# A change to a kernel

A Trainium2 kernel in Tile. Each change is traced through the code before it is run; then its result is given, and at the end why.

## The inputs

From the reference program:

~~~python
D_MODEL = 1024
BATCH = 1
SEQ = 512
DEPTH = 2
GRID_W = 64
CTX_LEN = 256
N_MIXERS = 3
N_MOD = 6
NORM_EPS = 1e-6
D_RNN = D_MODEL
RG_BLOCKS = 8
RG_BW = D_RNN // RG_BLOCKS
CONV_W = 4
RG_C = 8.0
HEAD_DIM = 128
N_Q_HEADS = D_MODEL // HEAD_DIM
N_KV_HEADS = 2
GQA_GROUP = N_Q_HEADS // N_KV_HEADS
Q_BLOCK = 128
ROPE_THETA = 10000.0
AXIS_DIM = HEAD_DIM // 2
N_FREQ = AXIS_DIM // 2
CHUNK = 128
D_CM = 2 * D_MODEL
CM_GROUPS = 8
CM_GW = D_CM // CM_GROUPS
N_GROUPS = 4
EXPERTS_PER_GROUP = 8
N_EXPERTS = N_GROUPS * EXPERTS_PER_GROUP
TOP_K = 2
D_EXPERT = 512
MOE_BLOCK = 128
kernel_name = "hybrid_rglru_gqa_gmlp_hmoe_prefix_dit"
~~~

The reference program's inputs, by name, type and shape:

~~~text
x: float32 [1, 512, 1024]
c: float32 [1, 1024]
ctx: float32 [1, 256, 1024]
c_ctx: float32 [1024]
ada_w: float32 [2, 1024, 6144]
ada_b: float32 [2, 6144]
norm_mix_g: float32 [2, 1024]
norm_ffn_g: float32 [2, 1024]
rg_w_in: float32 [1, 1024, 2048]
rg_conv_w: float32 [1, 4, 1024]
rg_conv_b: float32 [1, 1024]
rg_wa: float32 [1, 2, 8, 128, 128]
rg_ba: float32 [1, 2, 1024]
rg_wi: float32 [1, 2, 8, 128, 128]
rg_bi: float32 [1, 2, 1024]
rg_lambda: float32 [1, 2, 1024]
rg_w_out: float32 [1, 1024, 1024]
at_w_qkv: float32 [1, 1024, 1536]
at_q_g: float32 [1, 128]
at_k_g: float32 [1, 128]
at_w_o: float32 [1, 1024, 1024]
cm_w_in: float32 [0, 1024, 4096]
cm_ln_g: float32 [0, 2048]
cm_ln_b: float32 [0, 2048]
cm_w_s: float32 [0, 8, 128, 128]
cm_b_s: float32 [0, 8, 128]
cm_w_out: float32 [0, 2048, 1024]
moe_w_group: float32 [2, 1024, 4]
moe_b_group: float32 [2, 4]
moe_w_router: float32 [2, 1024, 4, 8]
moe_b_router: float32 [2, 4, 8]
moe_w_gate: float32 [2, 32, 1024, 512]
moe_w_up: float32 [2, 32, 1024, 512]
moe_w_down: float32 [2, 32, 512, 1024]
~~~

## The kernel

This version passes the check below. Parts that the changes do not touch are left out, as marked.

~~~python
from contextlib import ExitStack
import numpy as np
import concourse.bass as bass
import concourse.tile as tile
from concourse import mybir
from concourse.masks import make_identity
from concourse._compat import with_exitstack
F32 = mybir.dt.float32
FR = mybir.dt.float32r
BF = mybir.dt.bfloat16
I32 = mybir.dt.int32
AF = mybir.ActivationFunctionType
OP = mybir.AluOpType
AX = mybir.AxisListType
ET = mybir.EngineType
PSUM = bass.MemoryType.PSUM
DRAM = bass.MemoryType.DRAM
P = 128
D = 1024
KD = D // P
SEQ = 512
CTX = 256
TL = SEQ + 2 + CTX
C0 = SEQ + 2
NT0 = (SEQ + CTX) // P
NLAT = SEQ // P
EPS = 1e-6
GRID_W = 64
HD = 128
NEXP = 32
NG = 4
EPG = 8
DE = 512
SLOT = 64
# ... lines 35 to 37 left out
RE = (6, 8)
AT = 6
AT0 = 3
IDLE = 10
PLACE = 3
PICK = 10
# ... lines 44 to 50 stand in the diff
def plan(l):
    parts = [[(p[0] == "*", int(p.strip("*"))) for p in g.split("+")] for g in ORDER[l].split()]
    assert all(sum(m for _, m in g) == P for g in parts)
    f = len(FIXED[l])
# ... lines 55 to 60 stand in the diff
    for g in parts:
        b = []
        for star, m in g:
            if star:
                b.append((f, row, m))
                row += m
# ... lines 67 to 69 left out
            else:
                b.append((left[m].pop(0), 0, m))
        out.append(b)
    assert all(r < f for r, _, _ in out[0])
    return out, size
TOK0 = SEQ + CTX
MAXB = TOK0 // SLOT
class Stream:
# ... lines 78 to 91 left out
    def fill(self, limit=1000):
        while self.next < len(self.todo) and limit > 0 and (not self.hold or self.next < self.hold[0]):
            i = next((i for i in reversed(range(len(self.free))) if self.free[i] > 0 and self.next < self.pools[i][2]), None)
            if i is None:
# ... lines 96 to 103 left out
    def take(self):
        if not self.out:
            self.fill(1)
        t, i = self.out.pop(0)
        return t, i
    def done(self, i):
        self.free[i] += 1
        self.fill()
@with_exitstack
def hybrid_kernel(ctx: ExitStack, tc: tile.TileContext, A, out):
    nc = tc.nc
    ctx.enter_context(tc.manual_schedule())
    V, SC, PE, GP, SY = nc.vector, nc.scalar, nc.tensor, nc.gpsimd, nc.sync
# ... lines 117 to 133 left out
    def load_gu(t, l, e, c):
        w = (A["moe_w_gate"], A["moe_w_up"])[c % 2]
        k0 = c // 2 * 4
        src = w[l, e] if isinstance(e, int) else w[l, bass.ds(e, 1)].rearrange("o d f -> (o d) f")
        SY.dma_start(t.rearrange("p (k f) -> p k f", k=4), src.rearrange("(p k) f -> p k f", k=8)[:, k0:k0 + 4, :])
    def load_dn(t, l, e, c):
        w = A["moe_w_down"]
        src = w[l, e] if isinstance(e, int) else w[l, bass.ds(e, 1)].rearrange("o d f -> (o d) f")
        SY.dma_start(t.rearrange("p (k f) -> p k f", k=2),
                     src.rearrange("(p k) f -> p k f", k=4)[:, 2 * c:2 * c + 2, :])
    def load_dn_half(t, l, e, h):
        w = A["moe_w_down"]
        src = w[l, e] if isinstance(e, int) else w[l, bass.ds(e, 1)].rearrange("o d f -> (o d) f")
# ... lines 147 to 166 left out
    for i in range(4):
        if i:
            S.put(ada_loader(*ada_in_mix[i - 1], 4))
        S.put(cols_loader(A["rg_w_in"][0], D + i * 256, 256, 0, 8))
# ... lines 171 to 177 left out
    for c in range(4):
        S.put(cols_loader(A["rg_w_out"][0], 0, D, c * 2, 2))
# ... lines 180 to 182 left out
    for c, n in ((2, 3), (1, 4), (1, 1), (0, 4), (1, 3), (1, 1)):
        for _ in range(c):
            S.put(qkv.pop(0))
        for _ in range(n):
            S.put(adas.pop(0))
    for c in range(4):
        S.put(cols_loader(A["at_w_o"][0], 0, D, c * 2, 2))
    stream_moe(1)
    cp = ctx.enter_context(tc.tile_pool(name="cp", bufs=1, side="left"))
    dr = ctx.enter_context(tc.tile_pool(name="dr", bufs=1, space=DRAM))
# ... lines 193 to 199 left out
    xin = [yf[:, t * D:(t + 1) * D] for t in range(NT0)]
    for t in range(NT0):
        SC.dma_start(xin[t], A["x"][0, t * P:(t + 1) * P, :] if t < NLAT else A["ctx"][0, (t - NLAT) * P:(t - NLAT + 1) * P, :])
# ... lines 203 to 213 left out
    S.fill()
    ident = cp.tile([P, P], F32, name="ident")
    make_identity(nc, ident)
    iof = cp.tile([P, TOK0], F32, name="iof")
    GP.iota(iof, pattern=[[1, TOK0]], base=0, channel_multiplier=0, allow_small_or_imprecise_dtypes=True)
    bonus = cp.tile([P, 2, NEXP], F32, name="bonus")
    GP.memset(bonus, 0.0)
    for l in range(2):
        for i, e in enumerate(FIXED[l]):
            GP.memset(bonus[:, l, e:e + 1], 8192.0 / 2 ** i)
    caps = []
    for l in range(2):
        c_ = cp.tile([P, NEXP], F32, name=f"caps{l}")
        cap = plans[l][1]
        a = 0
        while a < NEXP:
# ... lines 230 to 232 left out
            GP.memset(c_[:, a:b], float(cap[a]))
            a = b
        caps.append(c_)
    rnk = cp.tile([P, EPG], F32, name="rnk")
    GP.iota(rnk, pattern=[[-1, EPG]], base=EPG, channel_multiplier=0, allow_small_or_imprecise_dtypes=True)
    pid = cp.tile([P, 1], F32, name="pid")
    GP.iota(pid, pattern=[[0, 1]], base=0, channel_multiplier=1, allow_small_or_imprecise_dtypes=True)
    ones = cp.tile([P, P], BF, name="ones")
    GP.memset(ones, 1.0)
    tri = cp.tile([P, P], BF, name="tri")
    V.tensor_scalar(tri, iof[:, 0:P], pid, None, op0=OP.is_gt)
    bonc = cp.tile([NEXP, 2], F32, name="bonc")
    V.memset(bonc, 0.0)
    bon1 = cp.tile([NEXP, 1], F32, name="bon1")
    for l in range(2):
        for i, e in enumerate(FIXED[l]):
            V.tensor_scalar(bon1, pid[0:NEXP], float(e), 8192.0 / 2 ** i, op0=OP.is_equal, op1=OP.mult)
            V.tensor_add(bonc[:, l:l + 1], bonc[:, l:l + 1], bon1)
    iofc = cp.tile([P, NEXP], F32, name="iofc")
# ... lines 252 to 257 stand in the diff
    modc = {}
    colc = {}
    csil = small[0:16, 2 * P:3 * P]
    SC.activation(csil, cin, AF.Tanh, scale=0.5)
    V.scalar_tensor_tensor(csil, csil, 1.0, cin, op0=OP.add, op1=OP.mult)
    V.tensor_scalar(csil, csil, 0.5, None, op0=OP.mult)
    cl = cp.tile([P, KD, 32], F32, name="cl")
    GP.memset(cl, 0.0)
    prc = cp.tile([P, 88], F32, name="prc")
# ... lines 267 to 286 left out
    def ada_end(l, u, ps, bt, gt, tr):
        row = bt
        V.tensor_add(row, ps, bt)
        if gt is not None:
            a, b = (64, 128) if u == 0 else (0, 64)
            V.scalar_tensor_tensor(row[a:b, :], row[a:b, :], 1.0, gt[a:b, :], op0=OP.add, op1=OP.mult)
        if u:
            d = dr.tile([P, 512], F32, name=f"modd{l}{u}")
            GP.dma_start(d, row)
            mod_dram[l, u] = d
        def columns():
            tp = tr()
            for c in range(4):
                PE.transpose(tp[:, c, :], row[:, c * P:(c + 1) * P], ident)
            kds = ((0, 1), (1,), (0,))[u]
            m = cp.tile([P, len(kds), 2, KD], F32, name=f"modc{l}{u}")
            (modc if u == 0 else colc)[l if u == 0 else (l, u)] = m
            src = tp.rearrange("p c (kd jj r) -> p kd r jj c", kd=2, jj=2, r=32)
            for i, kd in enumerate(kds):
                for s in range(2):
                    V.tensor_copy(m[:, i, s, :].rearrange("p (jj c) -> p jj c", jj=2), src[:, kd, s, :, :])
        return columns
    def bcast_row(dst, l, u, kd, s, eng):
        src = mod_dram[l, u].rearrange("(kd jj r) f -> kd r jj f", kd=2, jj=2)[kd, s]
        eng.dma_start(dst.rearrange("p (j f) -> p j f", j=2), src[None].broadcast_to([P, 2, 512]))
    def rstd_a(pool, ms, n, nm, dim, tag="rs_r"):
# ... lines 313 to 326 left out
    def norm_x(l, xt, xn, pool, jk):
        ms = pool.tile([P, NT0], F32, tag="nt_ms", name=f"ntms{l}")
        for t in range(NT0):
            SC.activation(jk[:, t * D:(t + 1) * D], xt[t], AF.Square, accum_out=ms[:, t:t + 1])
        r = rstd_of(pool, ms, NT0, f"n{l}", D)
        for t in range(NT0):
            if t % 2:
                SC.activation(xn[t], xt[t], AF.Identity, scale=r[:, t:t + 1])
            else:
                V.tensor_scalar(xn[t], xt[t], r[:, t:t + 1], None, op0=OP.mult)
    def turn(xn, z, k):
        for t in range(NT0):
            PE.transpose(z[t // NLAT][:, t % NLAT * P:(t % NLAT + 1) * P], xn[t][:, k * P:(k + 1) * P], ident)
# ... lines 340 to 353 left out
    mp = mps.enter_context(tc.tile_pool(name="mp", bufs=1, side="left"))
    zps = ExitStack()
    psz = zps.enter_context(tc.tile_pool(name="psz", bufs=3, space=PSUM))
    psa = zps.enter_context(tc.tile_pool(name="psa", bufs=1, space=PSUM))
# ... lines 358 to 388 left out
        return lambda: psa.tile([P, 4, P], F32, tag="tr", name=f"adat{nm}")
    with tc.tile_pool(name="pro", bufs=1, side="right") as pro:
        side00 = ada_side(0, 0, gpool=pro)
        S.fill()
        tp = psa.tile([P, 512], F32, tag="tr", name="csT")
# ... lines 394 to 396 left out
        zz = cp.tile([P, KD, 2], F32, name="zz")
# ... lines 398 to 408 left out
        def params():
            tp = psz.tile([P, 1024], F32, tag="z", name="prT")
# ... lines 411 to 506 left out
            hw.append(psp.tile([1, ns, 36], F32, tag="tr", name=f"hw{l}"))
# ... lines 508 to 514 left out
            ps = psp.tile([P, ns, 36], F32, tag="tr", name=f"hb{l}")
# ... lines 516 to 518 left out
    def rows_of(l, pool, s, u, kd, nm):
        t = pool.tile([P, D], F32, name=f"{nm}{l}{s}")
        bcast_row(t, l, u, kd, s, GP)
        return t
    class Pre:
        def __init__(self, l, rc, pool, psp, psz, lg, hfd, pj):
            self.l, self.pool, self.psp, self.psz, self.lg, self.hfd, self.pj = l, pool, psp, psz, lg, hfd, pj
            self.rwg, self.rbh = rc
            self.gates, self.G, self.H = [], [], []
            self.nt = NT0 if l == 0 else NLAT
            self.tm, self.ms, self.rs, self.r, self.hT, self.tz = {}, {}, {}, {}, {}, {}
            self.ls = pool.tile([P, self.nt, 36], F32, name=f"ls{l}")
        def stream(self, t):
            return 0 if t < NLAT else 1
        def gate(self, t):
            tm = self.pool.tile([P, D], F32, tag=("hf", "tm")[self.l], name=f"ptm{self.l}{t}", bufs=(3, 1)[self.l])
            o, g = self.pj.ps.pop(t), self.gates[self.stream(t)]
# ... lines 536 to 542 left out
        def add(self, t):
            V.tensor_add(xs[t], xs[t], self.tm[t])
        def square(self, t, g):
# ... lines 546 to 548 left out
            SC.activation(self.tm[t], xs[t], AF.Square, accum_out=self.ms[g][:, i:i + 1])
        def rstd_a(self, g):
            self.rs[g] = rstd_a(self.pool, self.ms[g], len(g), f"m{self.l}{g[0]}", D, f"rr{g[0]}")
        def rstd_b(self, g):
            r = rstd_b(*self.rs.pop(g))
            for i, t in enumerate(g):
                self.r[t] = r[:, i:i + 1]
        def norm(self, t, eng, q=GP):
            s = self.stream(t)
            hf = self.tm.pop(t)
            if self.l and t != 2:
                hf = self.pool.tile([P, D], F32, tag="hf", name=f"hf{self.l}{t}", bufs=2)
            V.scalar_tensor_tensor(hf, xs[t], self.r[t], self.G[s], op0=OP.mult, op1=OP.mult)
            eng.tensor_add(hf, hf, self.H[s])
            q.dma_start(self.hfd[t * P:(t + 1) * P, :], hf)
        def half(self, t, q):
            if q == 0:
                self.hT[t] = self.pool.tile([P, KD, P], F32, tag="hT", name=f"hT{self.l}{t}")
            tz = self.psp.tile([P, 4, P], F32, tag="tr", name=f"tz{self.l}{t}{q}")
            for k in range(4):
                PE.transpose(tz[:, k, :], xs[t][:, (4 * q + k) * P:(4 * q + k + 1) * P], ident)
            SC.activation(self.hT[t][:, 4 * q:4 * q + 4, :], tz, AF.Copy)
        def whole(self, t):
            self.hT[t] = self.pool.tile([P, KD, P], F32, tag="hT", name=f"hT{self.l}{t}")
            tz = self.psz.tile([P, KD, P], F32, tag="z", name=f"tz{self.l}{t}")
            for k in range(KD):
                PE.transpose(tz[:, k, :], xs[t][:, k * P:(k + 1) * P], ident)
            self.tz[t] = tz
        def copies(self, t, q):
            tz = self.tz[t][:, 4 * q:4 * q + 4, :]
            if q:
                SC.activation(self.hT[t][:, 4:8, :], tz, AF.Copy)
            else:
                V.tensor_copy(self.hT[t][:, 0:4, :], tz)
        def mm(self, t):
            hT = self.hT.pop(t)
            for k in range(KD):
                PE.matmul(self.lg[:, t, :], lhsT=hT[:, k, :], rhs=self.rwg[:, self.stream(t), k, :],
# ... lines 587 to 589 left out
    def first(pool, oh, val, mx, n, shape, nm):
        m2 = pool.tile(shape[:-1], F32, name=f"fm{nm}")
        desc = rnk[:, EPG - n:EPG]
        for _ in range(len(shape) - 2):
            desc = desc[:, None]
        V.tensor_tensor(oh, val, mx[..., None].broadcast_to(shape), op=OP.is_equal)
        V.tensor_tensor(oh, oh, desc.broadcast_to(shape), op=OP.mult)
        V.tensor_reduce(m2, oh, axis=AX.X, op=OP.max)
        V.tensor_tensor(oh, oh, m2[..., None].broadcast_to(shape), op=OP.is_equal)
    def columns(pool, tps, n, tid, w, nm):
        tp = pool.tile([P, 4, 5], F32, tag="tpc", name=f"tpc{nm}")
        V.tensor_copy(tp[:, 0:n, :], tps[:, 0:n, 0:5])
# ... lines 602 to 610 stand in the diff
        return quad(n - 1)[0] + 1
    def in_quad(q, n):
        return [j for j in range(n) if quad(j)[0] == q]
    class Tables:
        def __init__(self, l, nt, rp, hfd):
            self.l, self.nt, self.rp, self.xp, self.hfd = l, nt, rp, rp, hfd
            self.groups = plans[l][0]
            NQ = quads(len(self.groups))
            self.tn = rp.tile([P, NQ, 4], F32, name=f"tn{l}")
            self.wn = rp.tile([P, NQ, 4], F32, name=f"wn{l}")
# ... lines 621 to 632 stand in the diff
                a = 0
                for r, b, m in self.groups[j]:
                    e = r if q else FIXED[self.l][r]
                    GP.iota(ios[:, i, a:a + m], pattern=[[1, m]], base=e * CODE + b, channel_multiplier=0,
# ... lines 637 to 643 stand in the diff
            st = {}
            ohs = []
            def more():
                i = len(ohs)
                if i < 2 * nt:
                    oh = pool.tile([P, 512], BF, tag="oh", name=f"oh{l}{q}{i}", bufs=3)
                    V.tensor_scalar(oh[:, 0:n * P], self.ios[q][:, 0:n].rearrange("p j s -> p (j s)"),
                                    code[:, i // 2, i % 2:i % 2 + 1], None, op0=OP.is_equal)
                    ohs.append(oh)
            def one(i):
                if i == 0:
                    st["tb"] = tb_()
                more()
                PE.matmul(st["tb"][:, 0:n * P], lhsT=self.vals[:, i // 2, i % 2, :], rhs=ohs[i][:, 0:n * P],
# ... lines 658 to 665 stand in the diff
                for j in range(n):
                    PE.transpose(tp[:, j, 0:5], tbs[:, j * P:(j + 1) * P], ident[:5, :5])
                columns(pool, tp, n, self.tn[:, q, 0:n], self.wn[:, q, 0:n], f"{l}{q}")
                V.tensor_copy(self.ix[:, q, 0:n], self.tn[:, q, 0:n])
            def prepare():
                more()
                more()
# ... lines 673 to 681 stand in the diff
        el4 = ls[:, :, 4:36].rearrange("p t (g e) -> p t g e", g=NG)
        s2 = [P, nt]
        gm = pool.tile(s2, F32, name=f"gm{l}")
        V.tensor_reduce(gm, gl, axis=AX.X, op=OP.max)
        goh = pool.tile([P, nt, NG], F32, name=f"goh{l}")
        first(pool, goh, gl, gm, NG, [P, nt, NG], f"g{l}")
        ge = pool.tile([P, nt, NG], F32, name=f"gexp{l}")
        V.tensor_tensor(ge, gl, gm[..., None].broadcast_to([P, nt, NG]), op=OP.subtract)
        SC.activation(ge, ge, AF.Exp)
        gs = pool.tile(s2, F32, name=f"gs{l}")
        V.tensor_reduce(gs, ge, axis=AX.X, op=OP.add)
        em = pool.tile([P, nt, NG, EPG], F32, tag="em", name=f"em{l}")
        V.tensor_tensor(em, el4, goh[..., None].broadcast_to([P, nt, NG, EPG]), op=OP.mult)
        el = pool.tile([P, nt, EPG], F32, name=f"el{l}")
        V.tensor_reduce(el, em.rearrange("p t g e -> p t e g"), axis=AX.X, op=OP.add)
# ... lines 697 to 701 left out
        V.tensor_reduce(m1, el, axis=AX.X, op=OP.max)
        first(pool, o1, el, m1, EPG, s3, f"a{l}")
        V.scalar_tensor_tensor(el, o1, -3.0e38, el, op0=OP.mult, op1=OP.add)
        V.tensor_reduce(m2, el, axis=AX.X, op=OP.max)
        first(pool, o2, el, m2, EPG, s3, f"b{l}")
        E = [pool.tile([P, nt, NG, EPG], F32, name=f"E{i}{l}") for i in range(2)]
        for i, o in enumerate((o1, o2)):
# ... lines 709 to 728 left out
        vals = tabs.vals
# ... lines 730 to 735 left out
        p1 = pool.tile([NEXP, NEXP], F32, name=f"p1{l}")
        pcs = pool.tile([NEXP, 1], F32, name=f"pcs{l}")
        cs = pool.tile([1, NEXP], F32, name=f"cs{l}")
        cb_ = pool.tile([P, NEXP], F32, name=f"cbase{l}")
        perm[l] = rp.tile([1, NEXP], I32, name=f"permi{l}")
# ... lines 741 to 746 stand in the diff
            def one(i):
                ef[i] = pool.tile([P, nt, NG, EPG], F32, tag="em", name=f"ef{nm}{i}{l}").rearrange("p t g e -> p t (g e)")
                V.tensor_mul(ef[i], E[i].rearrange("p t g e -> p t (g e)"), rb2)
            return [lambda: V.tensor_tensor(rb2, rk, base[:, None, :].broadcast_to([P, nt, NEXP]), op=OP.add)] + [
                g for i in range(2) for g in (lambda i=i: one(i), lambda i=i: V.tensor_reduce(code[:, :, i], ef[i], axis=AX.X, op=OP.add))]
        weights = [lambda: V.scalar_tensor_tensor(den, e2, 1.0, gs, op0=OP.add, op1=OP.mult),
                   lambda: V.reciprocal(w[:, :, 0], den),
                   lambda: V.tensor_mul(w[:, :, 1], w[:, :, 0], e2),
                   lambda: V.tensor_copy(vals[:, :, :, 2], w),
                   lambda: V.tensor_sub(w, w, vals[:, :, :, 2]),
                   lambda: V.tensor_copy(vals[:, :, :, 3], w),
                   lambda: V.tensor_sub(w, w, vals[:, :, :, 3]),
                   lambda: V.tensor_copy(vals[:, :, :, 4], w)]
        def sums_of_pairs():
            ps["p"] = psp.tile([P, 2, NEXP], F32, tag="tr", name=f"pcol{l}")
            PE.matmul(ps["p"][0:NEXP, 0, 0:1], lhsT=gtb, rhs=ones[0:NEXP, 0:1], start=True, stop=True)
            PE.matmul(ps["p"][:, 1, :], lhsT=ones[0:NEXP, :], rhs=gtb, start=True, stop=True)
        def permuted():
            pm_ = psp.tile([1, 2, NEXP], F32, tag="tr", name=f"perm{l}")
# ... lines 766 to 768 left out
        SC.activation(key, cn, AF.Copy)
        SC.activation(ccs, cc, AF.Copy)
# ... lines 771 to 776 left out
        for c in codes(tabs.first, iofc, "f"):
            c()
            weights.pop(0)()
        def pairs():
            sums_of_pairs()
            SC.activation(pcs, ps["p"][0:NEXP, 0, 0:1], AF.Copy)
            SC.activation(cb_, ps["p"][:, 1, :], AF.Copy, scale=float(CODE))
            GP.tensor_scalar(p1, iof[0:NEXP, 0:NEXP], pcs, None, op0=OP.is_equal)
        def known():
# ... lines 786 to 792 stand in the diff
            step()
            while weights:
                weights.pop(0)()
            at.get(i, idle)()
        tabs.fetch(0)
        nbf = pool.tile([P, D], F32, tag="hT", name=f"nbf{l}")[0:1, 0:NEXP * MAXB].rearrange("p (e b) -> p e b", e=NEXP)
        V.tensor_tensor(nbf, cs[:, :, None].broadcast_to([1, NEXP, MAXB]),
                        nbt[:, None, :].broadcast_to([1, NEXP, MAXB]), op=OP.is_gt)
        V.tensor_reduce(cs, nbf, axis=AX.X, op=OP.add)
        V.tensor_copy(nb[:, 0:NEXP], cs)
        V.tensor_reduce(nba, cs, axis=AX.X, op=OP.add)
        V.tensor_copy(nb[:, NEXP:], nba)
        return nb
    def moe(l, nt, tabs, nb, rp, hfd, early, leave, each=lambda t, h: None):
        T = nt * P
        code, vals, tn, wn = tabs.code, tabs.vals, tabs.tn, tabs.wn
        groups = plans[l][0]
        NP_ = len(groups)
        def gates(ep):
            gf = [ep.tile([P, D], F32, name=f"gf{l}{s_}") for s_ in range(2 if l == 0 else 1)]
            for s_, g in enumerate(gf):
                bcast_row(g, l, 2, 1, s_, GP)
            return gf
        def make(ep, pm):
            def rows_T(X, n, nm, bufs, later=None):
                XT = ep.tile([P, KD, n], F32, tag="XT", name=f"XT{nm}", bufs=bufs)
                def half(hf):
                    xt = pm.tile([P, 4, n], F32, tag="ht", name=f"xt{nm}{hf}")
                    for k in range(4):
                        PE.transpose(xt[:, k, :], X[0:n, 4 * hf + k::8], ident[0:n, 0:n])
                    if hf:
                        V.tensor_copy(XT[:, 4:8, :], xt)
                    else:
                        SC.activation(XT[:, 0:4, :], xt, AF.Copy)
                half(0)
                if later is None:
                    half(1)
                else:
                    later.insert(1, lambda: half(1))
                return XT
            def ffn(XT, blocks, nm, filler, done, by_half=False):
                n = blocks[-1][0] + blocks[-1][1]
                unit = SLOT // 2 if any(m % SLOT for _, m, _ in blocks) else P
                def pieces(a, m):
                    return [(b, min(unit, a + m - b)) for b in range(a, a + m, unit)]
                def steps(c0, nc_, parts, lhs, out, last, full):
                    for c in range(nc_):
                        ws = [use(c0 + c) for _, _, use in blocks]
                        for i, (k, g, at_) in enumerate(parts(c)):
                            for (a, m, _), (w, _) in zip(blocks, ws):
                                for a, m in pieces(a, m):
                                    at = {} if m == P else {"tile_position": (0, a)}
                                    PE.matmul(out[g][a:a + m], lhsT=lhs[:, k, a:a + m], rhs=w[:, at_:at_ + 512],
                                              start=(k == 0), stop=(k == last), **at)
                            if i == 3:
                                for _, end in ws:
                                    end()
                            if k == last:
                                full[g]()
                            filler()
                gu_parts = lambda c: [(c // 2 * 4 + kk, c % 2, kk * 512) for kk in range(4)]
                def dn_parts(c):
                    order = ((0, 0), (0, 1), (1, 0), (1, 1)) if c == 0 else ((0, 0), (1, 0), (0, 1), (1, 1))
                    return [(2 * c + kk, g, kk * D + g * 512) for kk, g in order]
                G = [pm.tile([P, 512], F32, tag="gu", name=f"G{nm}{g}", bufs=2) for g in range(2)]
# ... lines 858 to 863 left out
                steps(0, 4, gu_parts, XT, G, 7,
                      (first_half, lambda: V.scalar_tensor_tensor(h_[0:n], t[0:n], 0.5, u, op0=OP.mult, op1=OP.mult)))
                filler(True)
                hp_ = pm.tile([P, 4, P], F32, tag="ht", name=f"hp{nm}")
# ... lines 868 to 870 left out
                SC.activation(hs[:, :, 0:n], hp_[:, :, 0:n], AF.Copy)
                filler(True)
                Y = [pm.tile([P, 512], F32, tag="yy", name=f"Y{nm}{h}", bufs=2) for h in range(2)]
# ... lines 874 to 891 left out
                steps(4, 2, dn_parts, hs, Y, 3, [lambda h=h: done(h, Y[h]) for h in range(2)])
            def gate_of(gf, tid, nm):
# ... lines 894 to 896 left out
                g = ep.tile([P, D], F32, tag="gs", name=f"gs{nm}")
                V.tensor_scalar(m, tid, float(SEQ), None, op0=OP.is_ge)
                V.scalar_tensor_tensor(g, gf[1], m, gf[0], op0=OP.mult, op1=OP.add)
                return g
            def weigh(h, Y, w, g, n, yh_, yl_, nm):
                yt = ep.tile([P, 512], F32, tag=("ft", "fh")[h], name=f"yt{nm}")
                V.scalar_tensor_tensor(yt[0:n], Y[0:n], w[0:n], g[0:n], op0=OP.mult, op1=OP.mult)
                SC.activation(yh_[0:n], yt[0:n], AF.Copy)
                return lambda: V.tensor_sub(yl_[0:n], yt[0:n], yh_[0:n].bitcast(F32))
            def combine(t, h, C, yh_, yl_, n, nm):
                cm = pm.tile([P, 512], F32, tag="cm", name=f"cm{nm}{t}{h}", bufs=2)
                for i, y in enumerate((yh_, yl_)):
                    PE.matmul(cm, lhsT=C[0:n, t * P:(t + 1) * P], rhs=y[0:n], start=(i == 0), stop=(i == 1))
                a = xs[t][:, h * 512:(h + 1) * 512]
# ... lines 911 to 913 left out
        ep = es.enter_context(tc.tile_pool(name=f"ep{l}", bufs=1, side="right"))
        pm = es.enter_context(tc.tile_pool(name=f"pm{l}", bufs=1, space=PSUM))
        rows_T, ffn, gate_of, weigh, combine = make(ep, pm)
        NQ = quads(NP_)
        ringB = es.enter_context(tc.tile_pool(name=f"ringB{l}", bufs=RB[l], side="right"))
        S.add_pool(ringB, RB[l], f"rb{l}", until=S.mark[l])
        S.hold.pop(0)
        S.fill()
        tabs.rows(1, ep)
        fill, sums = [], []
# ... lines 924 to 931 stand in the diff
            for j, blocks in enumerate(groups[:keep]):
                a = j * P
                for r, b, m in blocks:
                    for u, v in enumerate((r * CODE + b, r * CODE + b + m, a - r * CODE - b)):
                        GP.memset(ends[:, u, n:n + 1], float(v))
                    a += m
# ... lines 938 to 948 stand in the diff
                V.tensor_reduce(inside[:, 1, u], c, axis=AX.X, op=OP.add)
# ... lines 950 to 966 stand in the diff
        def filler(gap=False):
            if gap:
                n = 2
                slots[1] -= 1
            else:
# ... lines 972 to 974 left out
                n = 2 * -(-max(len(fill) - 2 * slots[1], 0) // max(slots[0] + 2, 2))
            for _ in range(min(n, len(fill))):
                fill.pop(0)()
        def drain():
            while fill:
                fill.pop(0)()
        held = {}
        def user(r, j):
            def use(c):
                while (r, c) not in held:
                    held[chunks[l].pop(0)] = S.take()
                return held[r, c][0], (lambda: S.done(held.pop((r, c))[1])) if last_use[r] == j else (lambda: None)
            return use
        last_use = {}
        for j, blocks in enumerate(groups):
            for r, _, _ in blocks:
                last_use[r] = j
        for j, blocks in enumerate(groups):
# ... lines 993 to 995 left out
                gs.append(gate_of(gf, tn[:, q, i:i + 1], f"{l}_{j}"))
            idle = lambda: None
            if j:
                fill[:0] = [gated, idle]
            if j + 1 < NP_:
# ... lines 1001 to 1012 stand in the diff
                more = []
            elif q and q + 1 < NQ:
# ... lines 1015 to 1021 stand in the diff
                more = more[n:]
            XT = XTs[j]
            C = []
            def places(j=j, q=q, i=i, C=C):
                C.append(ep.tile([P, T], FR, tag="C", name=f"C{l}_{j}"))
                V.tensor_scalar(C[0], iof[:, 0:T], tn[:, q, i:i + 1], None, op0=OP.is_equal)
            if j >= keep:
                fill.insert(min(len(fill), 3 + 2 * nt), places)
            if keep and j == PLACE:
                fill += place_steps()
            if keep and j > PICK:
                todo = [c for c in range(2 * nt) if PICK + 1 + c // 3 == j]
                at_ = max(len(fill) // 3, 4)
                for u, c in reversed(list(enumerate(todo))):
                    fill.insert(min(at_ * (u + 1), len(fill)), lambda c=c: picked_up(c))
                    fill.insert(min(at_ * u, len(fill)), lambda c=c: pick(c))
# ... lines 1038 to 1045 left out
            def add(t, h, C=C, ys=ys, j=j, end=end):
                combine(t, h, C[0], ys[2 * h], ys[2 * h + 1], P, f"{l}p{j}_")
                sums.pop()
                if end:
                    each(t, h)
            def done(h, Y, j=j, q=q, i=i, ys=ys, gs=gs, rest=rest, add=add, end=end):
                if j < keep:
                    while sums:
                        fill.pop(0)()
# ... lines 1055 to 1057 left out
                    SC.dma_start(kept[j * P:(j + 1) * P, c], yt)
                    return
                while sums and not (end and h):
                    fill.pop(0)()
# ... lines 1062 to 1064 left out
                if end:
                    while len(fill) > 1:
                        fill.pop(0)()
                    rest.pop()()
                    drain()
                    sums.extend(range(nt))
                    fill.extend([lambda t=t: add(t, h) for t in range(nt)])
# ... lines 1072 to 1075 left out
            if j == 0:
                tabs.fetch(2)
            if not end and j >= keep:
                sums += range(2 * nt)
                fill += [lambda t=t, h=h, add=add: add(t, h) for t in range(nt) for h in range(2)]
# ... lines 1081 to 1086 left out
        with tc.If(va > 0, preferred_fallthrough_block=False):
            with ExitStack() as fs:
                ep = fs.enter_context(tc.tile_pool(name=f"fp{l}", bufs=1, side="right"))
                pm = fs.enter_context(tc.tile_pool(name=f"fm{l}", bufs=1, space=PSUM))
                rows_T, ffn, gate_of, weigh, combine = make(ep, pm)
# ... lines 1092 to 1095 left out
                V.scalar_tensor_tensor(first_row, iof[:, 0:NEXP], float(CODE), caps[l], op0=OP.mult, op1=OP.add)
                co = ep.tile([P, nt, 2], F32, name=f"co{l}")
                with tc.For_i(0, NEXP, 1) as i:
                    V.tensor_scalar(co, code, first_row[:, bass.ds(i, 1)], None, op0=OP.subtract)
                    n = nc.values_load(nb[0:1, bass.ds(i, 1)], min_val=0, max_val=MAXB,
                                       skip_runtime_bounds_check_because="a count of blocks of a layer's tokens")
                    with tc.For_i(0, n, 1):
                        e = nc.values_load(perm[l][0:1, bass.ds(i, 1)], engines=[ET.SP], min_val=0, max_val=NEXP - 1,
# ... lines 1104 to 1109 left out
                        tb = pm.tile([5, SLOT], F32, tag="ht", name=f"ftb{l}")
                        for t in range(nt):
                            for c in range(2):
                                oh = ep.tile([P, SLOT], BF, tag="foh", name=f"foh{l}{t}{c}")
                                V.tensor_scalar(oh, iof[:, 0:SLOT], co[:, t, c:c + 1], None, op0=OP.is_equal)
# ... lines 1115 to 1121 stand in the diff
                        w = ep.tile([P, 1], F32, name=f"fwt{l}")
                        columns(ep, tp, 1, tid, w, f"f{l}")
# ... lines 1124 to 1130 stand in the diff
                        V.tensor_scalar(C, iof[:, 0:T], tid, None, op0=OP.is_equal)
                        def done(h, Y):
                            ya = ep.tile([P, 512], FR, name=f"fya{l}{h}")
                            yb = ep.tile([P, 512], FR, name=f"fyb{l}{h}")
                            weigh(h, Y, w, g[:, h * 512:(h + 1) * 512], SLOT, ya, yb, f"f{l}{h}")()
                            for t in range(nt):
                                combine(t, h, C, ya, yb, SLOT, f"f{l}")
                        ffn(XT, [(0, SLOT, lambda c: (ch[c], lambda: None))], f"f{l}", lambda gap=False: None, done)
                        V.tensor_scalar(co, co, float(-SLOT), None, op0=OP.add)
# ... lines 1140 to 1145 left out
    def y_split(k):
        a, b = k * TOK0, (k + 1) * TOK0
        m = min(b, (a // 2048 + 1) * 2048)
        for u, v in ((a, m), (m, b)):
            if u < v:
                src = yt_[:, k, u - a:v - a]
                V.tensor_copy(y_at(0, u, v), src)
                V.tensor_sub(y_at(1, u, v), src, y_at(0, u, v).bitcast(F32))
    if True:
# ... lines 1155 to 1158 left out
        def scans(n, xc, ge, tr, ti, av):
            hs = []
            def one(d):
                a, bb = av[d], tr[d]
# ... lines 1163 to 1173 left out
            return [lambda: one(0), lambda: one(1), lambda: (V if n == KD - 1 else GP).tensor_add(hs[0], hs[0], hs[1]),
                    lambda: V.tensor_mul(yt_[:, n, :], ge, hs[0])]
# ... lines 1176 to 1186 left out
        for n in range(KD):
# ... lines 1188 to 1198 left out
            SC.activation(cb[:, 2:TL + 2], zx[:, 0:TL], AF.Copy)
# ... lines 1200 to 1218 left out
            ge = mp.tile([P, SEQ + CTX], F32, tag="ge", name=f"ge{n}", bufs=2)
# ... lines 1220 to 1239 left out
            tr, ti = [], []
# ... lines 1241 to 1295 left out
    xp = ctx.enter_context(tc.tile_pool(name="xp", bufs=1, side="left"))
    rp0 = ExitStack()
    rp = rp0.enter_context(tc.tile_pool(name="rp0", bufs=1, side="left"))
    xs = [(xp if t < NLAT else rp).tile([P, D], F32, name=f"xs{t}") for t in range(NT0)]
# ... lines 1300 to 1318 left out
    tabs = Tables(0, NT0, rp, hfd0)
# ... lines 1320 to 1411 left out
    with tc.tile_pool(name="ap", bufs=1, side="right") as ap, tc.tile_pool(name="pq", bufs=1, space=PSUM) as pq:
        tabs = {}
        for nm, src in (("c", A["rope_c"]), ("s", A["rope_s"])):
            tabs[nm] = ap.tile([P, NLAT, HD], F32, tag="qr", name=f"rope{nm}", bufs=2)
            GP.dma_start(tabs[nm], src)
        rope = {}
        for nm, g in (("q", A["at_q_g"]), ("k", A["at_k_g"])):
# ... lines 1419 to 1465 left out
        rp = rp1.enter_context(tc.tile_pool(name="rp1", bufs=1, side="left"))
# ... lines 1467 to 1541 left out
        for _ in range(3):
# ... lines 1543 to 1545 left out
        for _ in range(2):
# ... lines 1547 to 1561 left out
        for _ in range(4):
# ... lines 1563 to 1593 left out
    with tc.tile_pool(name="sp", bufs=1, side="right") as sp_, tc.tile_pool(name="ps", bufs=1, space=PSUM) as pss:
# ... lines 1595 to 1661 left out
        steps = []
        for i in range(-1, n + 3):
            ready = [] if steps else sorted(pv)
            if i >= 3 and (i - 3) % 4 == 3:
                assert not steps
                steps = attend(i - 3)
# ... lines 1668 to 1691 left out
    with ExitStack() as ph:
        wp = ph.enter_context(tc.tile_pool(name="wp1", bufs=1, side="right"))
        psz = ph.enter_context(tc.tile_pool(name="psz1", bufs=3, space=PSUM))
        psa = ph.enter_context(tc.tile_pool(name="psa1", bufs=1, space=PSUM))
# ... lines 1696 to 1702 left out
        tabs = Tables(1, NLAT, rp, hfd1)
        tabs.rows(0, wp)
        pj.start(range(3))
        pj.ps[3] = [psa.tile([P, 512], F32, tag=tag, name=f"o13{tag}") for tag in ("tr", "ada")]
# ... lines 1707 to 1743 left out
        tabs.xp = rp1.enter_context(tc.tile_pool(name="rx1", bufs=1, side="left"))
# ... lines 1745 to 1766 left out
def consts():
    rows = SEQ // GRID_W
# ... lines 1769 to 1796 left out
~~~

## The check

Each version is built for the chip and then run in the instruction-level simulator with its race detector on. The run must end, and the outputs must be finite and agree with the reference within bounds. A version can fail by a data race, a semaphore race, a deadlock, NaN or inf, wrong values, a read of memory that it has not written, or a refusal by the build. The simulator fills memory that was never written with NaN and refuses most reads of bytes that still belong to an earlier tile. Tile gives a tile its slot at its first write; tiles of one tag take their slots in the order in which the code first writes them, while other ready work may be reordered; a deadlock over slots is found when the kernel is built.

## Change 1, to the kernel above

~~~diff
--- before.py
+++ after.py
@@ -44,7 +44,7 @@
 AT1 = 6
 ORDER = (
     "64+64 64+64 64+64 64+64 128 64+64 *128 *32+96 96+32 128 96+32 96+32 64+64 64+64 64+64 32+32+32+32 64+64",
-    "64+64 32+96 96+32 64+64 96+32 64+64 32+32+32+32 128 96+32 64+64 64+32+32 96+32 32+32+32+32 64+64",
+    "64+64 32+96 96+32 64+64 96+32 64+64 32+32+32+32 128 96+32 64+64 64+32+32 96+32 64+32+32 64+64",
 )
 FIXED = ((0, 1, 2), (0, 2, 3))
 KEEP = (9, 0)
@@ -55,6 +55,7 @@
     new = [m for g in parts for star, m in g if not star]
     stars = [m for g in parts for star, m in g if star]
     size = new[:f] + ([sum(stars)] if stars else []) + sorted(new[f:], reverse=True)
+    size += [0] * (NEXP - len(size))
     assert len(size) == NEXP and max(size[f:]) == size[f]
     left = {h: [r for r in range(f + bool(stars), NEXP) if size[r] == h] for h in set(size)}
     out, n, row = [], 0, 0
@@ -252,6 +253,10 @@
     V.tensor_scalar(iofc, iof[:, 0:NEXP], float(CODE), None, op0=OP.mult)
     pid16 = cp.tile([NEXP, 1], BF, name="pid16")
     V.tensor_copy(pid16, pid[0:NEXP])
+    ntc = cp.tile([5, 2], F32, name="ntc")
+    V.memset(ntc, 0.0)
+    for l, n in enumerate((NT0, NLAT)):
+        V.memset(ntc[0:1, l:l + 1], float(n))
     nbt = cp.tile([1, MAXB], F32, name="nbt")
     GP.iota(nbt, pattern=[[SLOT, MAXB]], base=0, channel_multiplier=0, allow_small_or_imprecise_dtypes=True)
     mod_dram = {}
@@ -602,9 +607,9 @@
         V.scalar_tensor_tensor(tid, tp[:, 0:n, 0], float(P), tp[:, 0:n, 1], op0=OP.mult, op1=OP.add)
         V.tensor_add(w, tp[:, 0:n, 2], tp[:, 0:n, 3])
         V.tensor_add(w, w, tp[:, 0:n, 4])
-    def gather(X, n, idx, hfd):
-        GP.indirect_dma_start(out=X[0:n, :], out_offset=None, in_=hfd,
-                              in_offset=bass.IndirectOffsetOnAxis(ap=idx, axis=0))
+    def gather(X, n, idx, src, rows):
+        GP.indirect_dma_start(out=X[0:n, :], out_offset=None, in_=src,
+                              in_offset=bass.IndirectOffsetOnAxis(ap=idx, axis=0), bounds_check=rows - 1, oob_is_err=False)
     def quad(j):
         return divmod(j + 3, 4) if j else (0, 0)
     def quads(n):
@@ -621,12 +626,13 @@
             self.ix = rp.tile([P, NQ, 4], I32, name=f"ix{l}")
             self.vals = rp.tile([P, nt, 2, 5], BF, name=f"vals{l}")
             for t in range(nt):
-                GP.memset(self.vals[:, t, :, 0:1], float(t))
+                GP.memset(self.vals[:, t, :, 0:1], float(t - nt))
             V.tensor_copy(self.vals[:, :, :, 1].rearrange("p t c -> p (t c)"), pid.broadcast_to([P, nt * 2]))
             self.code = rp.tile([P, nt, 2], F32, name=f"code{l}")
             self.first = rp.tile([P, nt, 2], F32, name=f"first{l}")
             self.X = {}
             self.ios = {}
+            self.rows_ = None
         def rows(self, q, pool):
             ios = pool.tile([P, len(in_quad(q, len(self.groups))) if q == 0 else 4, P], F32, tag="ios", name=f"ios{self.l}{q}")
             for i, j in enumerate(in_quad(q, len(self.groups))):
@@ -637,7 +643,7 @@
                             allow_small_or_imprecise_dtypes=True)
                     a += m
             self.ios[q] = ios
-        def steps(self, q, pool, tb_, tp_, tag, extra=()):
+        def steps(self, q, pool, tb_, tp_, tbs_, extra=()):
             l, nt = self.l, self.nt
             n = len(in_quad(q, len(self.groups)))
             code = self.first if q == 0 else self.code
@@ -658,8 +664,8 @@
                           start=(i == 0), stop=(i == 2 * nt - 1))
             def end():
                 tb = st["tb"][:, 0:n * P]
-                tbs = pool.tile([P, D if tag == "hT" or KEEP[l] else 512], F32, tag=tag, name=f"tbs{l}{q}")[0:5, 0:n * P]
-                SC.activation(tbs, tb, AF.Copy)
+                tbs = tbs_(f"tbs{l}{q}")[0:5, 0:n * P]
+                SC.activation(tbs, tb, AF.Identity, bias=ntc[:, l:l + 1])
                 for f in extra:
                     f()
                 tp = tp_()
@@ -673,9 +679,14 @@
             return [prepare] + [lambda i=i: one(i) for i in range(2 * nt)] + [end]
         def fetch(self, j):
             q, i = quad(j)
-            X = self.xp.tile([P, D], F32, tag="X", name=f"X{self.l}_{j}")
-            gather(X, P, self.ix[:, q, i:i + 1], self.hfd)
+            X = self.place()
+            gather(X, P, self.ix[:, q, i:i + 1], self.hfd, self.nt * P)
             self.X[j] = X
+        def place(self):
+            if self.rows_ is None:
+                self.rows_ = self.xp.tile([P, D], F32, tag="X", name=f"X{self.l}")
+                GP.memset(self.rows_, 0.0)
+            return self.rows_
     def routing(l, nt, pre, rp, pool, psp, psz_, tabs):
         ls = pre.ls
         gl = ls[:, :, 0:4]
@@ -741,6 +752,7 @@
         nb = rp.tile([1, NEXP + 1], I32, name=f"nb{l}")
         nba = pool.tile([1, 1], F32, name=f"nba{l}")
         ps = {}
+        tabs.place()
         def codes(code, base, nm):
             rb2 = pool.tile([P, nt, NEXP], F32, tag="rb2", name=f"rb{nm}{l}")
             ef = {}
@@ -786,7 +798,8 @@
             V.tensor_copy(perm[l], ps["m"][:, 0, :])
             V.tensor_sub(cs, ps["m"][:, 1, :], caps[l][0:1, :])
         table = tabs.steps(0, pool, lambda: psz_.tile([P, 1024], F32, tag="z", name=f"tb{l}0")[0:5, 0:512],
-                           lambda: psp.tile([P, 4, P], F32, tag="tr", name=f"tp{l}0"), "hT", codes(tabs.code, cb_, "c"))
+                           lambda: psp.tile([P, 4, P], F32, tag="tr", name=f"tp{l}0"),
+                           lambda nm: pool.tile([P, D], F32, tag="hT", name=nm), codes(tabs.code, cb_, "c"))
         idle = lambda: None
         at = {3: pairs, 5: permuted, 7: known}
         for i, step in enumerate(table):
@@ -924,8 +937,9 @@
         keep = KEEP[l]
         if keep:
             none = keep * P
-            kept = dr.tile([none + 1, D], F32, name=f"kept{l}")
-            GP.dma_start(kept[none:none + 1].rearrange("o (p f) -> (o p) f", p=P), zz[:, 0:4, :].rearrange("p a b -> p (a b)"))
+            kept = dr.tile([none, D], F32, name=f"kept{l}")
+            got = ep.tile([P, D], F32, name=f"got{l}")
+            GP.memset(got, 0.0)
             nb_ = sum(len(blocks) for blocks in groups[:keep])
             ends = ep.tile([P, 3, nb_], F32, name=f"ends{l}")
             n = 0
@@ -938,11 +952,13 @@
                     n += 1
             inside = ep.tile([P, 2, 2, nt * 2], F32, name=f"inside{l}")
             place = ep.tile([P, nt * 2], I32, name=f"place{l}")
+        def tbs_(nm):
+            return got if keep else ep.tile([P, 512], F32, tag="tbs", name=nm)
         def place_steps():
             cf = code.rearrange("p t c -> p (t c)")
             sh = [P, nt * 2, nb_]
             def ge(u):
-                c = ep.tile([P, D], F32, tag="tbs", name=f"ge{l}{u}")[:, 0:nt * 2 * nb_].rearrange("p (c s) -> p c s", s=nb_)
+                c = got[:, 0:nt * 2 * nb_].rearrange("p (c s) -> p c s", s=nb_)
                 V.tensor_tensor(c, cf[:, :, None].broadcast_to(sh), ends[:, u, None, :].broadcast_to(sh), op=OP.is_ge)
                 V.tensor_reduce(inside[:, 0, u], c, axis=AX.X, op=OP.add)
                 V.tensor_tensor(c, c, ends[:, 2, None, :].broadcast_to(sh), op=OP.mult)
@@ -950,17 +966,15 @@
             def last():
                 d = inside[:, :, 0]
                 V.tensor_sub(d, d, inside[:, :, 1])
-                a = inside[:, 0, 0]
-                V.scalar_tensor_tensor(a, cf, float(-none), a, op0=OP.add, op1=OP.mult)
+                a = inside[:, 0, 1]
+                V.scalar_tensor_tensor(a, cf, float(-none), inside[:, 0, 0], op0=OP.add, op1=OP.mult)
                 V.scalar_tensor_tensor(place, a, float(none), inside[:, 1, 0], op0=OP.add, op1=OP.add)
             return [lambda: ge(0), lambda: ge(1), last]
-        picked = {}
         def pick(i):
-            picked[i] = ep.tile([P, D], F32, tag="tbs", name=f"pick{l}{i}")
-            gather(picked[i], P, place[:, i:i + 1], kept)
+            gather(got, P, place[:, i:i + 1], kept, none)
         def picked_up(i):
             t = i // 2
-            V.tensor_add(xs[t], xs[t], picked.pop(i))
+            V.scalar_tensor_tensor(xs[t], got, inside[:, 0, 0, i:i + 1], xs[t], op0=OP.mult, op1=OP.add)
         XTs = {0: rows_T(tabs.X.pop(0), P, f"{l}p0", 2, fill)}
         gf = gates(ep)
         slots = [1, 0]
@@ -1001,12 +1015,12 @@
                 def nxt(j=j):
                     XTs[j + 1] = rows_T(tabs.X.pop(j + 1), P, f"{l}p{j + 1}", 2, fill)
                     if 0 < j < NP_ - 2:
-                        fill.insert(1, lambda: tabs.fetch(j + 2))
+                        fill.insert(2, lambda: tabs.fetch(j + 2))
                 if j:
                     fill.insert(min(len(fill), AT), nxt)
             if j == 0:
                 more = tabs.steps(1, ep, lambda: pm.tile([5, 512], F32, tag="tb", name=f"tb{l}1"),
-                                  lambda: pm.tile([P, 4, P], F32, tag="ht", name=f"tp{l}1"), "tbs")
+                                  lambda: pm.tile([P, 4, P], F32, tag="ht", name=f"tp{l}1"), tbs_)
                 if l == 0:
                     more.append(lambda: V.tensor_sub(gf[1], gf[1], gf[0]))
                 fill += more + [lambda: tabs.fetch(1), gated] + [idle] * IDLE + [nxt]
@@ -1015,7 +1029,7 @@
                 if i == 0:
                     tabs.rows(q + 1, ep)
                     more = tabs.steps(q + 1, ep, lambda q=q: pm.tile([5, 512], F32, tag="tb", name=f"tb{l}{q + 1}"),
-                                      lambda q=q: pm.tile([P, 4, P], F32, tag="ht", name=f"tp{l}{q + 1}"), "tbs")
+                                      lambda q=q: pm.tile([P, 4, P], F32, tag="ht", name=f"tp{l}{q + 1}"), tbs_)
                     fill.insert(AT + 3, more.pop(0))
                 n = len(more) // 2 if i == 0 else len(more)
                 fill += more[:n]
@@ -1115,7 +1129,7 @@
                                 PE.matmul(tb, lhsT=vals[:, t, c, :], rhs=oh, start=(t == 0 and c == 0), stop=(t == nt - 1 and c == 1))
                         tbs = ep.tile([5, P], F32, name=f"ftbs{l}")
                         V.memset(tbs, 0.0)
-                        V.tensor_copy(tbs[:, 0:SLOT], tb)
+                        SC.activation(tbs[:, 0:SLOT], tb, AF.Identity, bias=ntc[:, l:l + 1])
                         tp = pm.tile([P, 1, 8], F32, tag="ht", name=f"ftp{l}")
                         PE.transpose(tp[:, 0, 0:5], tbs, ident[:5, :5])
                         tid = ep.tile([P, 1], F32, name=f"ftid{l}")
@@ -1124,7 +1138,8 @@
                         i2 = ep.tile([P, 1], I32, name=f"fix{l}")
                         V.tensor_copy(i2, tid)
                         X = ep.tile([P, D], F32, name=f"fX{l}")
-                        gather(X, SLOT, i2[0:SLOT, 0:1], hfd)
+                        V.memset(X, 0.0)
+                        gather(X, SLOT, i2[0:SLOT, 0:1], hfd, T)
                         XT = rows_T(X, SLOT, f"f{l}", 1)
                         g = gate_of(gf, tid, f"f{l}")
                         C = ep.tile([P, T], FR, tag="fC", name=f"fC{l}")
~~~

### Trace

**Step 1. Inventory, in diff order.**
- `ORDER[1]`: group 12 becomes `64+32+32`.
- `plan`: `size` is padded with zeros.
- `ntc` [5,2] F32 in `cp`; row 0 holds nt.
- `gather` takes `src` and `rows`, with `bounds_check=rows - 1, oob_is_err=False`.
- `vals` column 0 becomes t − nt.
- `steps` takes the factory `tbs_`; the table copy becomes `Identity` with a bias.
- `fetch` and `place` use one `rows_` tile of tag "X", cleared once; `routing` calls `tabs.place()`.
- `moe`: `kept` loses its zero row; `got` [P,1024] replaces tag "tbs" where keep is nonzero; `ge`, `last`, `pick` and `picked_up` are rewritten.
- `fill.insert(1…)` becomes 2 for the fetch.
- The fallback gets the bias, a memset of `X` and the bounded gather.

**Step 2. Plan of layer 1.** The old block counts are 2,2,2,2,2,2,4,1,2,2,3,2,4,2 = 32; the new ones sum to 31. Group 12 still sums to 128. Padding gives one zero, so the length is 32. `left[0]` holds rank 31 and no group pops it. The first three entries stay 64, 64, 32, so group 0 still has ranks below 3. Rank 31 gets capacity 0; if it has tokens, `cs` = count − 0 is positive and `nbf` counts blocks for the fallback. `64+32+32` has pieces of 32 at 0, 32, 64 and 96, and group 10 already has that shape. `stream_moe` and the construction of `chunks` are left out; the printed `user` only asks for ranks found in groups.

**Step 3. Does an empty slot get an index the gather skips?** For nt = 6, `vals` column 0 is −6..−1, exact in bf16. A filled slot gives (t − 6) + 6 = t. An empty one gives 0 + 6, so tid = 768, and `rows - 1` = 767 excludes it. For layer 1 it is 512 against 511. In `places`, `iof[:, 0:T]` stops at T − 1, so the C row is all zero; the weight is also 0. `ntc` rows 1–4 are zero from the full memset, so position and weights are unaltered. The bias is [5,1] from partition 0, as is the table: ScalarE may read PSUM, and it takes a per-partition bias pointer. The [0:1] memsets also start at partition 0.

**Step 4. Skipped rows: is anything unwritten read?** `rows_` has all 128×1024 elements cleared by `GP.memset` before its first gather. A skipped row then holds zero or an earlier token's finite row. Its FFN result is multiplied by weight 0. `gate_of` gives a finite gate for tid = T. The fallback clears its `X` before each gather; columns 64–127 of `tbs` stay zero from the memset, and only `i2[0:SLOT]` is used.

**Step 5. One shared X: can a fetch overwrite rows still to be transposed?** Formerly a new tile waited for the old one's release; now program order decides which data a reader sees. Take j = 5. `nxt` calls `rows_T`, which issues half 0 and does `later.insert(1, half(1))`. With fill [a, b], this is [a, half1, b]; insertion at 2 gives [a, half1, fetch, b]. With [] it is [half1, fetch]; with [a] it is [a, half1, fetch]. Later insertions keep relative order. The last such fetch is at j = NP_−3, for NP_−1. The old position 1 would have put the fetch first; the 2 closes this.

**Step 6. The first trips.** `fetch(0)` is in `routing`; `XTs = {0: rows_T(...)}` issues half 0 and leaves half 1 in `fill`. `fetch(1)` is appended later behind `more`, hence after half 1. `fetch(2)` stands after group 0's FFN. Is half 1 of rows 1 out by then? `nxt` ends the fill list at j = 0 and leaves half 1 behind it. The deciding lines 1072–1075 are left out. Group 1 takes `XTs[1]` and reads its k 4–7 at c = 2, so both halves are due about the group boundary; nothing printed shows a half left over.

**Step 7. `got` as scratch, layer 0 (17 groups).** It is cleared, then used for tables (5 rows, at most 512 columns), `ge`, then picks. Quads 2, 3 and 4 have their steps at j = 1–2, 5–6 and 9–10; place steps are added at j = 3; picks run at j = 11–14, three each. `ge` and `end` write and consume `got` inside one closure.
Could an `end` fall between a pick and its use? Formerly all three used the single-slot tag "tbs". Such an `end` would have made ScalarE wait for the pick's release, while VectorE's `columns` preceded the releasing add: a deadlock. The passing order therefore excludes it, and those insertions are unchanged.

**Step 8. Order among picks.** With spacing A, u = 2 puts its add at 3A and its pick at 2A. Then u = 1 puts its add at 2A, ahead of pick 2, and its pick at A; u = 0 does likewise. The result is pick, add, pick, add, pick, add. A clamped pick landing after its add would formerly have been a missing key in `picked`. Tile orders the gather, the add and the next gather through the shared tile.

**Step 9. Place arithmetic.** `ge` fills the counts and offsets; `last` takes differences, so `inside[:, 0, 0]` is the 0/1 flag. The product now goes to `inside[:, 0, 1]`, whose count was already consumed by the subtraction, and the flag survives. Flag 1 gives `place` = code + offset, a row of `kept`; flag 0 gives 1152, above the bound 1151. The add multiplies `got` by flag column i = 2t + c, matching `cf`. For flag 0 `got` is finite, so the term is 0. All 1152 rows are written by groups 0–8 before j = 11.

**Step 10. Space and closures.** `got` takes 4096 B per partition where "tbs" took 4096; `ntc` is a few bytes; `X` is the same size. For layer 1 `tbs_` never evaluates `got`. `tabs.place()` precedes `fetch(0)` in the same `routing`, so it uses the pool the fetch used. The GpSimd memset before the gather is ordered by Tile, and it touches SBUF only.

**Step 11. Weighing.** No printed line yields a fault. The riskiest new access is the gather into the shared `rows_` while half 1 of the previous rows is pending; `fill.insert(2, lambda: tabs.fetch(j + 2))` closes it for j > 0. What remains is the unseen boundary at j = 0 and the unseen stream of weights with a rank of size zero. The forecast is a pass.

Verdict before the run: it passes the check (chance of passing: 83 in 100).

### Result

The version passed the check. It also gave the right result on a Trainium2 chip.

## Why change 1 passed

A near version read memory that it had not written, or went out of bounds:

~~~text
IndexError: indirect indices [768] address outside the 786432-element indirect tensor and the bounds check lets them through
~~~

From that version to this one:

~~~diff
--- before.py
+++ after.py
@@ -610,5 +610,5 @@
     def gather(X, n, idx, src, rows):
         GP.indirect_dma_start(out=X[0:n, :], out_offset=None, in_=src,
-                              in_offset=bass.IndirectOffsetOnAxis(ap=idx, axis=0), bounds_check=rows * 1000, oob_is_err=False)
+                              in_offset=bass.IndirectOffsetOnAxis(ap=idx, axis=0), bounds_check=rows - 1, oob_is_err=False)
     def quad(j):
         return divmod(j + 3, 4) if j else (0, 0)
@@ -1016,5 +1016,5 @@
                     XTs[j + 1] = rows_T(tabs.X.pop(j + 1), P, f"{l}p{j + 1}", 2, fill)
                     if 0 < j < NP_ - 2:
-                        fill.insert(1, lambda: tabs.fetch(j + 2))
+                        fill.insert(2, lambda: tabs.fetch(j + 2))
                 if j:
                     fill.insert(min(len(fill), AT), nxt)
~~~

An empty table slot now names a row that does not exist. `vals` column 0 holds t − nt and the bias adds nt back, so a slot with no token gives nt·128 + 0: 768 in layer 0, 512 in layer 1. That is the riskiest point, because the gather receives this index on purpose. `bounds_check=rows - 1` makes the largest permitted index 767 or 511, and `oob_is_err=False` turns the excess index into a skipped row. `GP.memset(self.rows_, 0.0)` keeps a skipped row finite, its weight is 0, and `iof[:, 0:T]` has no match for tid = T. For the picks the empty index is 1152 against a bound of 1151.

The near version passed `bounds_check=rows * 1000`. For the 768-row source this is 768000, so index 768 got through. The source has 768 · 1024 = 786432 elements, the size in the message, and row 768 would start just past its end. The deciding rule, that an index the bound admits must lie inside the source, comes from the message; the numbers come from the code. The message does not name the gather; layer 0's token fetch is likely, as its source has that size.

The trace in hindsight. The forecast was right. Step 3 decided it: 768 against 767 and 512 against 511 both recount, and the near version's message shows the same index 768. Step 4 supplies the initialised rows, and step 9's 1152 against 1151 holds for the picks.

Step 5 is false in one absolute: "The old position 1 would have put the fetch first". With an empty list, inserting at 1 gives [half1, fetch]; only a nonempty list puts the fetch ahead of half 1. Its orders for position 2 recount correctly.

Step 6 rested on left-out lines for the group 0 boundary, and step 2 left the weight stream unseen. The pass settles both for the tested inputs. An isolated run of the older fetch position: not run.

To carry over. When a change gives empty slots of an indirect gather an out-of-range index, compute that index for every source and check that the bound is exactly the last row. Then check that the skipped destination rows were initialised and that their weight is zero.
